# A change to a kernel

A Trainium2 kernel in raw Bass. Each change is traced through the code before it is run; then its result is given, and at the end why.

## The inputs

From the reference program:

~~~python
D_MODEL = 1024
BATCH = 1
SEQ = 512
DEPTH = 1
GRID_W = 64
CTX_LEN = 256
MIX_WIDTH = D_MODEL
FOURIER_HEAD_DIM = 64
FOURIER_WIDTH = MIX_WIDTH // 4
FOURIER_HEADS = FOURIER_WIDTH // FOURIER_HEAD_DIM
SSD_WIDTH = MIX_WIDTH - FOURIER_WIDTH
SSD_HEAD_DIM = 64
SSD_HEADS = SSD_WIDTH // SSD_HEAD_DIM
SSD_GROUPS = 4
SSD_STATE = 128
GROUP_STATE = SSD_GROUPS * SSD_STATE
CONV_WIDTH = 3
CHUNK = 128
D_FF = 2816
N_MOD = 9
MACARON_WEIGHT = 0.5
EPS = 1e-6
CONV_DIM = GROUP_STATE + SSD_WIDTH + GROUP_STATE
PROJ_WIDTH = FOURIER_WIDTH + SSD_WIDTH + CONV_DIM + 2 * SSD_HEADS
DEPTH_2 = 2
HEAD_DIM = 64
BLOCK = 128
ROPE_THETA = 10000.0
FOX_HEADS = 8
DSA_HEADS = 8
IDX_HEADS = 4
IDX_DIM = 64
DSA_TOPK_MAX = 256
RET_HEADS = 8
SWA_Q_HEADS = 8
SWA_KV_HEADS = 2
SWA_WINDOW = 128
N_BRANCH = 4
BRANCH_WIDTH = 8 * HEAD_DIM
N_IN = sum(COL_SIZES)
_drawn_inputs = setup_inputs
def setup_inputs(seed=0):
    out = dict(first_inputs(seed))
    for name, value in second_inputs(seed + 1).items():
        if name != "x":
            out[name + "_2"] = value
    return out
def setup_inputs(seed=0):
    import zlib
    import numpy as np
    out = dict(_drawn_inputs(seed))
    spreads = {}
    factors = {'conv_b': 2.938,
     'd_skip': 3.075,
     'forget_bias_2': 40.416,
     'ret_norm_2': 6.945,
     'attn_sinks_2': 97.107,
     'ffn_norm_2': 3.054,
     'conv_b_2': 5.849,
     'final_norm_2': 21.71}
    for name, (base, spread) in spreads.items():
        noise = np.random.default_rng([zlib.crc32(name.encode()), seed]).standard_normal(out[name].shape)
        drawn = base * np.exp(spread * noise) if base else spread * noise
        out[name] = jnp.asarray(drawn.astype(out[name].dtype))
    for name, factor in factors.items():
        out[name] = (out[name] * factor).astype(out[name].dtype)
    return out
~~~

## The kernel

This version passes the check below. Parts that the changes do not touch are left out, as marked.

~~~python
from contextlib import ExitStack
import numpy as np
import concourse.bass as bass
from concourse import mybir
F32 = mybir.dt.float32
F32R = mybir.dt.float32r
ALU = mybir.AluOpType
ACT = mybir.ActivationFunctionType
AX = mybir.AxisListType
D = 1024
L = 512
LC = 256
# ... lines 13 to 24 left out
        s.append((key, tuple(pieces), 0, 8, sum(p[3] for p in pieces)))
# ... lines 26 to 92 left out
    at, where, out = 0, {}, []
# ... lines 94 to 162 left out
PLAIN = (0, 7, 9)
GAINS = [(6, 1, 1, "n1pre", None),
# ... lines 165 to 169 left out
HEADS = {"A": dict(order=0), "B": dict(order=1), "D": dict(order=2)}
PAIRS = [(t, j) for t in range(4) for j in range(4)]
def span(kind, j):
# ... lines 173 to 178 stand in the diff
    def step(self, kind, cost=0.0, **kw):
        self.items.append((dict(kind=kind, **kw), cost))
    def spent(self, cost):
        if self.tail:
            self.items.append((self.tail.pop(0), cost))
# ... lines 184 to 193 left out
    def fm(self, name, i, key, ver, N, nk=8, **kw):
# ... lines 195 to 218 left out
    def narrow(self, name, key, ver, N, M, **kw):
# ... lines 220 to 222 left out
        self.late.append(dict(kind="back", t=t))
    def lin(self, name, count, key, ver, N, nk=8, at=0, **kw):
        for m in range(count):
            t = self.fm(name, at + m, key, ver, N, nk, **kw)
            self.settle()
            self.step("evac", t=t)
    def tm(self, name, count, key, ver, nb, **kw):
        for c0 in range(count):
            tiles, k = [dict(name=name, i=c0, tb=tb, ver=ver, **kw) for tb in range(nb)], 0
            while k < 8:
                c = self.begin(key)
                _, _, _, w, n = self.stream[c]
                for tb in range(nb):
                    t = tiles[tb]
                    t["N"], t["c"] = n, c
                    for q in range(w):
                        self.step("mt", t=t, c=c, q=q, k=k + q, first=k + q == 0, last=k + q == 7,
                                  done=q == w - 1 and tb == nb - 1)
                        self.spent(3 * n / 2400.0)
                    if k + w == 8:
                        self.step("evac", t=t)
                k += w
    def rope(self, name, count, key, at=0, **kw):
        for m in range(at, at + count):
            t = self.fm(name, m, key, kw["ver"], L, l=kw["l"])
            self.flush()
            self.step("evac", t=t)
            self.tail = [None] * 4 + [dict(kind="rope", t=t, part=0), None, dict(kind="rope", t=t, part=1)]
# ... lines 251 to 271 left out
def do(kind, **kw):
    return dict(kind=kind, **kw)
# ... lines 274 to 285 left out
def schedule():
    stream, at, S = plan(), [0], []
    def fore():
        return Fore(stream, at)
    def ffn(f, key, ver, N, norm, conv=None):
        F = fore()
        for g in range(2):
            for j in range(11):
                jj = 11 * g + j
                first = ("fg", "fu", "fg") if f == 0 else ("fg", "fu")
# ... lines 296 to 316 left out
    first, main = [s for s in main[:done + 1] if s["kind"] != "gap"], main[done + 1:]
# ... lines 318 to 343 left out
    last, F.next = F.next, []
# ... lines 345 to 360 left out
    last, F.late = F.late + [do("turn", s="c", m=9)], []
# ... lines 362 to 366 left out
    B = [do("h0", g=0, d=0), do("h0", g=0, d=1)] + last + [do("h0", g=1, d=0), do("h0", g=1, d=1)]
# ... lines 368 to 398 left out
    B = []
    for h in range(14):
        k = h // 2 - 1
        if h == 3:
            B, scan = B + scan, []
        if h % 2 and k >= 0:
            B += [do("eb", k=k), do("u1", k=k)]
        if h < 12:
            B, scan = B + ([] if h else [do("bc", h=0)]) + [do("es", h=h)] + scan[:4], scan[4:]
        if h < 11:
            B.append(do("bc", h=h + 1))
        if 0 < h < 13:
            B, scan = B + [do("md", h=h - 1)] + scan[:3], scan[3:]
# ... lines 412 to 422 left out
    tiles = [dict(name="wo", i=m, N=L, ver=("mix",), c=whole + m) for m in range(3)]
# ... lines 424 to 454 left out
    for l in range(2):
        H = ("pn", 5 + 2 * l)
        def branch(F, n, o):
            for m in range(0, 8, 2):
# ... lines 459 to 466 left out
                for j in range(2):
                    t = dict(name="br", i=m + j, N=L, ver=("y", l, o), o=o, l=l, j=j, c=c)
                    for k in range(4):
                        F.step("mb", t=t, c=c, j=j, k=k, first=k == 0, last=k == 3, done=j == 1 and k == 3)
                        F.spent(3 * L / 2400.0)
                    F.step("evac", t=t)
# ... lines 473 to 480 stand in the diff
                    + [do("st", l=l, j=j, r=r) for r in range(16)] + [do("sl", l=l, j=j)])
# ... lines 482 to 499 left out
        B, last = select(1) + select(2) + select(3)[:9], select(3)[9:]
        S += weave(F, [do("gap")] * 6 + [do("wi", l=l), do("fg1", l=l), do("gap")] + B[:8] + [do("fg2", l=l)] + B[8:], 1.0)
        rounds = heads("A")
        for k, step in enumerate(last):
# ... lines 504 to 523 left out
        S += weave(F, heads("D"), 0.245) + [do("takey", l=l, o=2, t=t) for t in range(4)]
        F = fore()
        F.lin("gc", 4, "gc", H, L, l=l)
# ... lines 527 to 533 stand in the diff
        F = fore()
# ... lines 535 to 570 left out
    "pool_lo": ("lop",), "pool_rope": ("rp",),
# ... lines 572 to 578 stand in the diff
        assert event not in at, event
        at[event] = count[sem]
    def take():
        for _ in range(6):
            b = turn[0] % 6
            turn[0] += 1
            if not held[b]:
                held[b] = True
                return b
        raise AssertionError("no bank")
    def brief():
        b = take()
        held[b] = False
        return b
# ... lines 593 to 597 left out
    for s in S:
# ... lines 599 to 612 left out
                split(s["c"] + 2)
        elif k in ("mm", "mt", "mb"):
            t = s["t"]
            if s["first"]:
                t["bank"] = take()
            if s["done"]:
                mark("chunk", s["c"])
                if s["last"]:
                    t["full"] = ("chunk", s["c"])
            elif s["last"]:
                t["full"] = ("tm", t["name"], t.get("l"), t["i"], t["tb"]) if k == "mt" else ("br", t["l"], t["o"], t["i"])
# ... lines 624 to 874 left out
        elif k == "fg2":
            s["bank"] = brief()
            l = s["l"]
            mark("fF", l)
            mark("nF", l)
# ... lines 880 to 889 stand in the diff
        elif k == "sp2":
            for p in range(2):
                mark("pr", s["a"], s["l"], 2 * s["w"] + p)
        elif k == "s2":
            s["bank"] = [brief(), brief()]
            for p in range(2):
                u = (s["a"], s["l"], 2 * s["w"] + p)
                mark("tp", *u)
# ... lines 898 to 906 stand in the diff
                u = (s["l"], s["j"], s["h"] + p)
# ... lines 908 to 957 left out
    def wait_ge(self, sem, value):
        if self.met.get(sem.name, 0) < value:
            self.met[sem.name] = value
            self.e.wait_ge(sem, value)
def program(nc, WS, AW, CB, XT, CT, FW, PR, CN, OUT):
    STEPS, STREAM = schedule()
    VALUE = number(STEPS, STREAM)
    OFF, _ = offsets(STREAM)
# ... lines 966 to 973 left out
    for st in STEPS:
# ... lines 975 to 978 left out
    def at_byte(where, shape, dt=F32):
        names[0] += 1
        return place(f"b{names[0]}", shape, dt, where)
# ... lines 982 to 1003 left out
    HH = fixed.get([128, 8, L], F32R)
    HL = fixed.get([128, 8, L], F32R)
# ... lines 1006 to 1012 left out
    RQ = fixed.top
    Q = [fixed.get([128, 512]) for _ in range(11)]
# ... lines 1015 to 1019 left out
    HC, LW = r.get([128, 8, LC], F32R), r.get([128, 8, LC], F32R)
# ... lines 1021 to 1057 left out
    cs, cmb, blk = r.get([128, 1024]), r.get([128, 768]), r.get([128, 128])
    MG = r.get([128, 8, L])
    yf, yh, yl = r.get([128, 4, L]), r.get([128, 4, L], F32R), r.get([128, 4, L], F32R)
    Q1, Q2, K1, V1 = (r.get([128, 4, L]) for _ in range(4))
    KB_, VB_ = r.get([128, 2, L]), r.get([128, 4, 76])
# ... lines 1063 to 1068 stand in the diff
    DMAS = (["d_par", "d_io", "d_sel", "d_x0", "d_x1", "d_cx", "d_masks", "d_strips", "d_dd", "d_fw", "d_tab0", "d_tab1", "d_cs", "d_half0", "d_half1", "d_cm",
# ... lines 1070 to 1073 left out
    def n(*event):
        return s[SEM_OF[event[0]]], VALUE[event]
    def up(*event):
        sem = SEM_OF[event[0]]
        tally[sem] = tally.get(sem, 0) + 1
        assert tally[sem] == VALUE[event], event
        return s[sem]
# ... lines 1081 to 1086 left out
    def pv(name, i=0, w=1):
        return par[:, PAT[name] + i:PAT[name] + i + w]
    def lo_event(c):
        return ("lov" if ("lov", c) in VALUE else "lop", c)
    def upto(strip, j, lo, w, ofs=0):
# ... lines 1092 to 1105 left out
    sz, uf = yx[:, 0:6, :], yx[:, 6:8, :].rearrange("p a (b n) -> p (a b) n", b=2)
# ... lines 1107 to 1115 left out
    strip = flat_mg[:, 0:900]
# ... lines 1117 to 1123 stand in the diff
                  (("qi", 2), ("ki", 2), ("kd", 2), ("qb", 4), ("qd", 4), ("kc", 4), ("qc", 4)) for i in range(w)]
# ... lines 1125 to 1128 left out
    gain_step = {g[0]: k for k, g in enumerate(GAINS)}
# ... lines 1130 to 1162 left out
        return Q[4] if name in ("dt", "cdt") else Q[2]
# ... lines 1164 to 1169 left out
    def sp_program():
        sp = nc.sync
        at = Waits(sp)
# ... lines 1173 to 1181 left out
        for st in STEPS:
# ... lines 1183 to 1250 left out
            elif k == "out":
                i = st["i"]
                at.wait_ge(*n("o", i))
                sp.dma_start(OUT[:, 512 * i:512 * i + 512], Q[i if i < 6 else i + 1][:, :]).then_inc(s["d_out"], 16)
        at.wait_ge(s["d_out"], 128)
    def pe_program():
        pe = nc.tensor
        at = Waits(pe)
        freed = [None] * 8
        def bank_of(b):
            if freed[b] is not None:
                at.wait_ge(*n(*freed[b]))
            return PB[b]
        def source(ver, k):
# ... lines 1265 to 1276 left out
            if ver[0] == "mg":
                at.wait_ge(*n("mgl", ver[1], k))
                return HH, HL
            at.wait_ge(*n("yl", ver[1], ver[2], k))
            return yh, yl
        def three(out, a, b, first, last):
            pe.matmul(out, a[0], b[0], start=first, stop=False)
            pe.matmul(out, a[0], b[1], start=False, stop=False)
            return pe.matmul(out, a[1], b[0], start=False, stop=last)
        for st in STEPS:
            k = st["kind"]
            if k in ("mm", "mt", "mb"):
                t, c, x = st["t"], st["c"], st["k"]
                b = bank_of(t["bank"]) if st["first"] else PB[t["bank"]]
                at.wait_ge(*n(*lo_event(c)))
                hi, lo = source(t["ver"], x)
                wh, wl, N = whi[c % NS], wlo[c % NS], t["N"]
                if k == "mm":
                    rows = t.get("M", 128)
                    q = rows * st["q"]
                    p = three(b[0:rows, 0:N], (wh[:, q:q + rows], wl[:, q:q + rows]), (hi[:, x, 0:N], lo[:, x, 0:N]),
                              st["first"], st["last"])
                elif k == "mt":
                    q, a = N * st["q"], 128 * t["tb"]
                    p = three(b[:, 0:N], (hi[:, x, a:a + 128], lo[:, x, a:a + 128]), (wh[:, q:q + N], wl[:, q:q + N]),
                              st["first"], st["last"])
                else:
                    q = 256 * x + 128 * st["j"]
                    p = three(b[:, :], (wh[:, q:q + 128], wl[:, q:q + 128]), (hi[:, x, :], lo[:, x, :]),
                              st["first"], st["last"])
                if st["done"]:
                    p.then_inc(up("chunk", c), 1)
                elif st["last"]:
                    p.then_inc(up(*t["full"]), 1)
                if st["last"]:
                    freed[t["bank"]] = t["freed"]
            elif k in ("nadd", "nfin"):
                nid = st["nid"]
                i = 7 if k == "nfin" else st["i"] - 1
                if (nid in PLAIN and i >= 0) or i >= 6:
# ... lines 1317 to 1322 left out
                    first = i == (0 if nid in PLAIN else 6)
# ... lines 1324 to 1336 left out
            elif k == "idle":
                w = whi[st["c"] % NS]
                at.wait_ge(*n("hi", st["c"]))
# ... lines 1340 to 1352 left out
            elif k == "turn":
                m = st["m"]
                b = bank_of(st["bank"])
                if st["s"] == "x":
                    at.wait_ge(*n("cv3", "xb", m + 4))
                    o, nb = Q[(m + 4) % 4], 4
                else:
                    at.wait_ge(*n("cv3", "cx", m))
                    o, nb = Q[(14 + m) % 4], 2
# ... lines 1362 to 1517 left out
            elif k == "s1":
                a, l, (t, j) = st["a"], st["l"], PAIRS[st["w"]]
                lo, hi = span(a, j)
                w = hi - lo
                qT, kT, _, kof, _ = heads_of[a]
                for p in range(2):
# ... lines 1524 to 1529 left out
                    else:
                        at.wait_ge(*n("rope", "qb" if a == "B" else "qd", l, t))
                        at.wait_ge(*n("rope", "ki" if a == "B" else "kd", l, 1 if a == "B" else h // 4))
                        pe.matmul(b[:, 0:w], qT[rows, t, 128 * j:128 * j + 128], kT[rows, kof(h), lo:hi], start=True,
                                  stop=True).then_inc(up("s1", a, l, u), 1)
                if a == "A":
                    at.wait_ge(*n("nfl", l))
                    for p in range(2):
                        h, u, rows = 2 * t + p, 2 * st["w"] + p, slice(64 * p, 64 * p + 64)
                        pe.matmul(PB[st["bank"][p]][:, 0:w], selr[rows, 12 * p + h:12 * p + h + 1].to_broadcast([64, 128]), nFs[rows, lo:hi],
                                  start=False, stop=True).then_inc(up("s1", a, l, u), 1)
                for p in range(2):
                    freed[st["bank"][p]] = ("t1", a, l, 2 * st["w"] + p)
            elif k == "s2":
                a, l = st["a"], st["l"]
                lo, hi = span(a, PAIRS[st["w"]][1])
                for p in range(2):
                    u = 2 * st["w"] + p
                    b = bank_of(st["bank"][p])
                    at.wait_ge(*n("pr", a, l, u))
                    for i in range((hi - lo) // 128):
                        m = pe.transpose(b[:, 128 * i:128 * i + 128], Lg[u % 6][:, 128 * i:128 * i + 128], ident)
                    m.then_inc(up("tp", a, l, u), 1)
# ... lines 1553 to 1576 stand in the diff
                w = 128 * (j + 1)
                at.wait_ge(*n("rope", "ki", l, 0))
                for p in range(2):
                    h, rows = st["h"] + p, slice(64 * p, 64 * p + 64)
                    b = bank_of(st["bank"][p])
# ... lines 1582 to 1584 left out
            elif k == "c1":
# ... lines 1586 to 1589 left out
                for p in range(2):
                    u, rows = 2 * st["w"] + p, slice(64 * p, 64 * p + 64)
                    b = bank_of(st["bank"][p])
                    pe.matmul(b[:, 0:w], K1[rows, t, 128 * i:128 * i + 128], Q2[rows, t, 128 * i:512], start=True,
                              stop=True).then_inc(up("c1", l, u), 1)
                    freed[st["bank"][p]] = ("c1v", l, u)
            elif k == "c2":
# ... lines 1597 to 1605 left out
                m.then_inc(up("c2", l, st["w"]), 1)
                if i == 3:
                    freed[yb] = ("ra1", l, t)
            elif k == "rn1":
                l, t = st["l"], st["t"]
# ... lines 1611 to 1623 stand in the diff
        at = Waits(act)
        def split(j):
# ... lines 1626 to 1629 left out
            act.activation(whi[j % NS][:, 0:nk * w], raw[j % NR][:, 0:nk * w], ACT.Copy).then_inc(up("hi", j), 1)
        def pair_rows(x):
            act.activation(pick[:, :, :].rearrange("p d (c o) -> p d c o", c=2),
                           selr[:, :].rearrange("p (d c o) -> p d c o", d=2, o=1)[:, :, 2 * x:2 * x + 2, :].bitcast(
                               F32).to_broadcast([128, 2, 2, 64]), ACT.Copy).then_inc(up("ep", x), 1)
        for st in STEPS:
            k = st["kind"]
            if k == "init":
                act.dma_start(par[:, :], PR).then_inc(s["d_par"], 16)
                act.dma_start(io[:, :], CN[:, 0:256]).then_inc(s["d_io"], 16)
                act.dma_start(Q[0][:, 0:24], CN[:, 256:280]).then_inc(s["d_sel"], 16)
# ... lines 1641 to 1655 left out
            elif k == "evac":
# ... lines 1657 to 1663 left out
                if name in ("fg", "fu"):
# ... lines 1665 to 1677 left out
                    if cv is not None:
                        half = 0 if name == "fg" else 1
                        ch = i + 22 * half
                        act.activation(q[:, 0:N], b[:, 0:N], ACT.Identity, bias=pv("cb2", cv * 44 + ch),
                                       scale=pv("cw2", cv * 132 + 88 + ch)).then_inc(up("tapa", f, i, half), 1)
# ... lines 1683 to 1688 left out
                    else:
                        at.wait_ge(*n("fm", f, i))
                        act.activation(hh[:, i % 11, 0:N], q[:, 0:N], ACT.Copy).then_inc(up("hh", f, i), 1)
                elif name == "fd":
                    if t["g"] == 0 and t["conv"] is None:
# ... lines 1694 to 1696 left out
                        act.activation(yc[:, i, :] if f == 1 else yx[:, i, :], b[:, 0:N], ACT.Copy).then_inc(
                            up("y0", f, i), 1)
                elif name in ("xb", "cx"):
# ... lines 1700 to 1704 left out
                    o, ch = Q[x % 4], i if name == "xb" else 4 + i
                    act.activation(o[:, 0:N], b[:, 0:N], ACT.Identity, bias=pv("conv_b", ch),
                                   scale=pv("conv_w", 14 + ch)).then_inc(up("cv1", name, i), 1)
                elif name == "z":
                    if i < 5:
                        at.wait_ge(*n("h0p", 3, 1))
                    act.activation(sz[:, i, :], b[:, :], ACT.Tanh, scale=0.5).then_inc(up("z1", i), 1)
                elif name == "uf":
                    act.activation(uf[:, t["tb"], :], b[:, 0:256], ACT.Copy).then_inc(up("uf", t["tb"]), 1)
                elif name == "wo":
                    act.activation(yx[:, i, :], b[:, :], ACT.Copy).then_inc(up("wo", i), 1)
                elif name in ROPES:
                    x = rope_order.index((name, l, i))
                    if x % 22 >= 2:
                        at.wait_ge(*n("rope", *rope_order[x - 2]))
                    act.activation(Q[x % 2][:, :], b[:, :], ACT.Copy).then_inc(up("ra", name, l, i), 1)
                elif name in ("qa", "ka"):
                    act.activation((Q1 if name == "qa" else K1)[:, i, :], b[:, :], ACT.Copy).then_inc(
                        up("qk", name, l, i), 1)
                elif name in NARROW:
# ... lines 1725 to 1732 left out
                    rows = t["M"]
# ... lines 1734 to 1740 stand in the diff
                    o = t["o"]
                    if o == 0:
                        at.wait_ge(*n("nfl", l))
                        act.activation(MG[:, i, :], b[:, :], ACT.Tanh, scale=0.5).then_inc(up("gt", l, o, i), 1)
                    else:
# ... lines 1746 to 1751 left out
                        act.activation(Q[i % 2][:, :], b[:, :], ACT.Tanh, scale=0.5).then_inc(up("gt", l, o, i), 1)
                elif name == "gc":
                    at.wait_ge(*n("s1", "D", l, 31))
# ... lines 1755 to 1912 left out
            elif k == "gn5":
# ... lines 1914 to 1918 left out
                act.activation(HH[:, 2 + 3 * hf + o, :], sz[:, 3 * hf + o, :], ACT.Copy).then_inc(up("gh", hf, o), 1)
            elif k == "layer":
# ... lines 1921 to 1928 left out
                act.dma_start(blk[:, :], CN[:, CAT["blk"]:CAT["blk"] + 128]).then_inc(s["d_blk"], 16)
                act.dma_start(strip, CN[:, CAT["sf"]:CAT["sf"] + 900]).then_inc(s["d_strip"], 16)
            elif k == "fg2":
# ... lines 1932 to 1938 stand in the diff
                    h, u = 2 * t + p, 2 * st["w"] + p
                    q, sx = Lg[u % 6], stat[:, u, :]
                    at.wait_ge(*n("mx", a, l, u))
                    m = act.activation(q[:, 0:hi - lo], q[:, 0:hi - lo], ACT.Exp, bias=sx[:, 1:2], accum_out=sx[:, 2:3])
                    if a == "D":
                        m = act.activation(sx[:, 3:4], pv("sink", 8 * l + h), ACT.Exp, bias=sx[:, 1:2])
# ... lines 1945 to 1963 stand in the diff
                        at.wait_ge(*n("yl", l, o - 1, 3))
                    act.activation(yf[:, t, :], PB[6 + t % 2][:, :], ACT.Copy).then_inc(up("y", l, a, t), 1)
            elif k == "sq":
                l, j = st["l"], st["j"]
                for p in range(2):
# ... lines 1969 to 1973 left out
                    act.activation(Q[6 + x % 5][:, 0:128 * (j + 1)], PB[st["bank"][p]][:, 0:128 * (j + 1)],
# ... lines 1975 to 1992 stand in the diff
                    up("rl1", l, t), 1)
                at.wait_ge(*n("rl1", l, t))
                act.activation(rr[:, :], rr[:, :], ACT.Exp, scale=-0.5).then_inc(up("rl2", l, t), 1)
            elif k == "takey":
# ... lines 1997 to 2001 left out
                if o == 0:
                    at.wait_ge(*n("s1", "A", l, 31))
                else:
                    at.wait_ge(*n("chunk", BR[l, o - 1]))
                act.activation(yh[:, t, :], yf[:, t, :], ACT.Copy).then_inc(up("yh", l, o, t), 1)
            elif k == "mg":
# ... lines 2008 to 2010 left out
                act.activation(HH[:, i, :], MG[:, i, :], ACT.Copy, scale=0.5).then_inc(up("mgh", l, i), 1)
    def dve_program():
        dve = nc.vector
        at = Waits(dve)
# ... lines 2015 to 2038 left out
        def low(p, i):
            N, slots = PN[p]["N"], p_slots(p)
            q, hi, lo = slots[i % len(slots)], HC if p in (1, 3) else HH, LW if p in (1, 3) else HL
# ... lines 2042 to 2057 left out
        for st in STEPS:
# ... lines 2059 to 2075 left out
            elif k == "evac":
# ... lines 2077 to 2079 left out
                if name in ("fg", "fu"):
                    f, cv = t["f"], t["conv"]
                    q = Q[i % 2] if name == "fg" else Q[2 + i % 3]
                    if cv is not None:
                        half = 0 if name == "fg" else 1
# ... lines 2085 to 2145 left out
            elif k == "back":
                name = st["t"]["name"]
                if name in ("dt", "cdt"):
                    dst, nb = (dt, 4) if name == "dt" else (cdt, 2)
                    at.wait_ge(*n("bk", name, None))
                    dve.tensor_tensor(dst[:, :, :], PB[st["bank"]][:, 0:24 * nb].rearrange("p (i h) -> p i h", i=nb),
                                      pv("dtb", 0, 24).rearrange("p (o h) -> p o h", o=1).to_broadcast([128, nb, 24]),
                                      ALU.add).then_inc(up(name), 1)
# ... lines 2154 to 2171 left out
                    dve.tensor_scalar(mod[:, p, :], PB[st["bank"]][:, 0:2], pv("ada_b", p), None, ALU.add).then_inc(
                        up("ada", x), 1)
# ... lines 2174 to 2187 left out
            elif k == "gain":
                i, x, which, gname, half = GAINS[st["k"]]
# ... lines 2190 to 2266 left out
                own(dve.tensor_tensor(acol[:, :, :], PB[st["bank"]][:, 0:96].rearrange("p (i h) -> p i h", i=4),
                                      acol[:, :, :], ALU.subtract))
# ... lines 2269 to 2302 left out
                    p = dve.tensor_tensor(o, o, PB[st["bank"][y]][:, 0:384], ALU.add)
# ... lines 2304 to 2325 left out
                    p = dve.tensor_tensor(arhl[x:x + 12, :], PB[st["bank"]][x:x + 12, :], arhl[x:x + 12, :].bitcast(F32),
                                          ALU.subtract)
# ... lines 2328 to 2331 left out
                dve.tensor_tensor(HL[:, m, :], PB[st["bank"]][:, :], HH[:, m, :].bitcast(F32), ALU.subtract).then_inc(
                    up("fx", m), 1)
# ... lines 2334 to 2343 left out
                    p = dve.tensor_tensor(by_block(M[h % 4][:, d, :]), by_block(PB[st["bank"][d]][:, :]),
                                          acol_of[:, d, :, h:h + 1].to_broadcast([128, 4, 128]), ALU.min)
# ... lines 2346 to 2360 left out
                own(dve.tensor_tensor(a, a, PB[st["bank"][0]][:, :], ALU.mult))
                dve.tensor_tensor(b, b, PB[st["bank"][1]][:, :], ALU.mult).then_inc(up("yo", x), 1)
# ... lines 2363 to 2375 left out
            elif k == "gn5":
# ... lines 2377 to 2379 left out
                dve.tensor_tensor(HL[:, t, :], sz[:, t - 2, :], HH[:, t, :].bitcast(F32), ALU.subtract).then_inc(
                    up("gx", hf, o), 1)
            elif k == "wi":
                l = st["l"]
                at.wait_ge(*n("vt", "vb", l))
                dve.tensor_scalar(wi[:, :, :], VB_[:, :, 64:68], 0.0625, None, ALU.mult).then_inc(up("wi", l), 1)
            elif k == "fg1":
                l = st["l"]
                at.wait_ge(*n("vt", "vb", l))
# ... lines 2389 to 2399 left out
            elif k == "fg2":
                l = st["l"]
                at.wait_ge(*n("fF", l))
                dve.tensor_scalar(nF, PB[st["bank"]][:, :], 8.0, None, ALU.mult).then_inc(up("nF", l), 1)
                at.wait_ge(*n("nF", l))
                at.wait_ge(*n("nfh", l))
# ... lines 2406 to 2412 stand in the diff
                at.wait_ge(s["d_cm"], 16 * (l + 1))
                if a == "A":
# ... lines 2415 to 2417 left out
                elif a == "B":
# ... lines 2419 to 2422 left out
                for p in range(2):
# ... lines 2424 to 2427 left out
                    elif a != "A":
                        at.wait_ge(*n("tp", {"B": "A", "D": "B"}[a], l, before6(u)))
                    else:
                        at.wait_ge(*n("sc", l, 3, 3))
                    at.wait_ge(*n("s1", a, l, u))
                    dve.tensor_tensor_reduce(Lg[u % 6][:, 0:w], PB[st["bank"][p]][:, 0:w], mk, 0.125, -3e38, ALU.add, ALU.max,
                                             sx[:, 0:1]).then_inc(up("t1", a, l, u), 1)
                    at.wait_ge(*n("t1", a, l, u))
                    if a == "D":
                        dve.tensor_scalar(sx[:, 1:2], sx[:, 0:1], pv("sink", 8 * l + h), -1.0, ALU.max, ALU.mult).then_inc(
# ... lines 2438 to 2440 left out
            elif k == "sp2":
                a, l = st["a"], st["l"]
                lo, hi = span(a, PAIRS[st["w"]][1])
# ... lines 2444 to 2483 left out
            elif k == "c1":
                l, (t, i) = st["l"], PAIRS[st["w"]]
                w = 512 - 128 * i
                for p in range(2):
                    h, u = 2 * t + p, 2 * st["w"] + p
                    at.wait_ge(s[f"d_dh{h % 4}"], 16 * (2 * l + h // 4 + 1))
                    if u >= 6:
                        at.wait_ge(*n("c2", l, u // 2 - 3))
                    else:
                        at.wait_ge(*n("tp", "D", l, before6(u)))
                    at.wait_ge(*n("c1", l, u))
                    dve.tensor_tensor(Lg[u % 6][:, 0:w], PB[st["bank"][p]][:, 0:w], dh[h % 4][:, 0:w], ALU.mult).then_inc(
                        up("c1v", l, u), 1)
# ... lines 2497 to 2508 stand in the diff
                if o == 3:
                    at.wait_ge(*n("gv", l, t))
                    at.wait_ge(*n("yc", l, t))
                    dve.scalar_tensor_tensor(yf[:, t, :], yf[:, t, :], 0.5, Q1[:, t, :], ALU.mult, ALU.mult).then_inc(
# ... lines 2513 to 2515 left out
                dve.tensor_tensor(yl[:, t, :], yf[:, t, :], yh[:, t, :].bitcast(F32), ALU.subtract).then_inc(
                    up("yl", l, o, t), 1)
            elif k == "mg":
                l, i = st["l"], st["i"]
                at.wait_ge(*n("mgh", l, i))
                dve.scalar_tensor_tensor(HL[:, i, :], MG[:, i, :], 0.5, HH[:, i, :].bitcast(F32), ALU.mult,
                                         ALU.subtract).then_inc(up("mgl", l, i), 1)
# ... lines 2523 to 2530 left out
        at = Waits(pool)
        before = [None]
# ... lines 2533 to 2545 left out
        for st in STEPS:
# ... lines 2547 to 2579 left out
    for (_, pieces, k0, nk, n), at in zip(stream, off):
        if at in done:
# ... lines 2582 to 2585 left out
        for name, i, c0, w in pieces:
# ... lines 2587 to 2617 left out
~~~

## The check

Each version is built for the chip and then run in the instruction-level simulator with its race detector on. The run must end, and the outputs must be finite and agree with the reference within bounds. A version can fail by a data race, a semaphore race, a deadlock, NaN or inf, wrong values, a read of memory that it has not written, or a refusal by the build. The simulator fills memory that was never written with NaN and refuses most reads of bytes that still belong to an earlier tile.

## Change 1, to the kernel above

~~~diff
--- before.py
+++ after.py
@@ -173,6 +173,12 @@
     if kind == "D":
         return (0, 128) if j == 0 else (128 * j - 128, 128 * j + 128)
     return 0, 128 * (j + 1)
+def key_blocks(kind, half):
+    if half == 0:
+        return [(0, 0, 256), (1, 128, 256)]
+    if kind == "D":
+        return [(2, 0, 256), (1, 0, 128), (3, 128, 256)]
+    return [(0, 0, 256), (1, 0, 256), (2, 0, 256), (3, 128, 256)]
 class Fore:
     def __init__(self, stream, at):
         self.stream, self.at, self.items, self.tail, self.late, self.next = stream, at, [], [], [], []
@@ -473,8 +479,10 @@
         def heads(kind):
             out = []
             for k in range(len(PAIRS) + 4):
-                out.append([do(s, a=kind, l=l, w=w) for s, w in (("s3", k - 4), ("s2", k - 3), ("s1", k), ("sp2", k - 2))
-                            if 0 <= w < len(PAIRS)])
+                step = [do("s3", a=kind, l=l, w=(k - 5) // 2)] if k >= 5 and k % 2 else []
+                step += [do(s, a=kind, l=l, w=w) for s, w in (("s1", k), ("s2", k - 3), ("s1v", k), ("sp2", k - 2))
+                         if 0 <= w < len(PAIRS)]
+                out.append(step)
             return out
         def select(j):
             return ([do("sq", l=l, j=j, h=h) for h in (0, 2)] + [do("sm", l=l, j=j)]
@@ -527,7 +535,8 @@
         branch(F, 3, 2)
         B = []
         for k in range(len(PAIRS) + 2):
-            B.append([do(c, l=l, w=w) for c, w in (("c2", k - 2), ("c1", k)) if 0 <= w < len(PAIRS)])
+            B.append([do("c2", l=l, w=w) for w in ((k - 3, k - 2) if k % 2 and k > 2 else ())]
+                     + [do("c1", l=l, w=w) for w in (k,) if w < len(PAIRS)])
             if k >= 2 and (k - 2) % 4 == 3:
                 B += [do("rn1", l=l, t=(k - 2) // 4), do("rn2", l=l, t=(k - 2) // 4)]
         S += weave(F, B, 0.35) + [do("takey", l=l, o=3, t=t) for t in range(4)]
@@ -572,7 +581,7 @@
 }
 SEM_OF = {e: s for s, es in SIGNALS.items() for e in es}
 def number(S, stream):
-    at, count, held, turn, row_bank, part_bank, ada_bank = {}, {}, [False] * 6, [0], {}, {}, {}
+    at, count, held, turn, row_bank, part_bank, ada_bank, score_bank = {}, {}, [False] * 6, [0], {}, {}, {}, {}
     def mark(*event):
         sem = SEM_OF[event[0]]
         count[sem] = count.get(sem, 0) + 1
@@ -880,10 +889,13 @@
             mark("nfh", l)
             mark("nfl", l)
         elif k == "s1":
-            s["bank"] = [brief(), brief()]
+            s["bank"] = score_bank[s["w"] % 2] = [brief(), brief()]
+            for p in range(2):
+                mark("s1", s["a"], s["l"], 2 * s["w"] + p)
+        elif k == "s1v":
+            s["bank"] = score_bank[s["w"] % 2]
             for p in range(2):
                 u = (s["a"], s["l"], 2 * s["w"] + p)
-                mark("s1", *u)
                 mark("t1", *u)
                 mark("mx", *u)
                 mark("ex", *u)
@@ -898,9 +910,8 @@
                 mark("pt", *u)
         elif k == "s3":
             mark("s3", s["a"], s["l"], s["w"])
-            t, j = PAIRS[s["w"]]
-            if j == 3:
-                mark("y", s["l"], s["a"], t)
+            if s["w"] % 2:
+                mark("y", s["l"], s["a"], s["w"] // 2)
         elif k == "sq":
             s["bank"] = [brief(), brief()]
             for p in range(2):
@@ -1063,6 +1074,7 @@
     m8 = [None] + [r.get([128, 128 * (j + 1)]) for j in range(1, 4)]
     KD_, VD_ = r.get([128, 2, L]), r.get([128, 4, 128])
     Q11 = r.get([128, 512])
+    Pt = [at_byte(RQ + 4096 + 4096 * x, [128, 4, 256]) for x in range(2)]
     r = Region(RM)
     stat, wi, top2 = r.get([128, 32, 5]), r.get([128, 4, 4]), r.get([128, 2, 8])
     PB = [ctx.enter_context(nc.psum_tensor(f"ps{i}", [128, 512], F32)) for i in range(8)]
@@ -1117,7 +1129,7 @@
     lf = flat_mg[:, 1024:1056].rearrange("p (a b) -> p a b", a=4)
     ltmp = flat_mg[:, 1056:1184].rearrange("p (i a b) -> p i a b", i=4, a=4)
     nF, lfs, nFs = flat_mg[:, 1536:2048], flat_mg[:, 2048:2560].rearrange("p (a b) -> p a b", a=4), yh[:, 0, :]
-    Lg, Pt = [Q[5 + x] for x in range(6)], [Q[2], Q[3], Q[4], Q11]
+    Lg, Rt = [Q11] + [Q[6 + x] for x in range(5)], [Q[2], Q[3], Q[4], Q[5]]
     dh = [KB_[:, 0, :], KB_[:, 1, :], KD_[:, 0, :], KD_[:, 1, :]]
     ropes = {"qi": Q2, "ki": KB_, "kd": KD_, "qb": Q2, "qd": Q1, "kc": K1, "qc": Q2}
     rope_order = [(nm, l, i) for l in range(2) for nm, w in
@@ -1553,24 +1565,22 @@
                     freed[st["bank"][p]] = ("pt", a, l, u)
             elif k == "s3":
                 a, l, w = st["a"], st["l"], st["w"]
-                t, j = PAIRS[w]
-                lo, hi = span(a, j)
+                t, half = w // 2, w % 2
                 _, _, vt, _, vof = heads_of[a]
-                b = bank_of(6 + t % 2) if j == 0 else PB[6 + t % 2]
+                b = PB[6 + t % 2] if half else bank_of(6 + t % 2)
                 if a == "A":
                     at.wait_ge(*n("v", "va", l, 1, 3))
                 else:
                     at.wait_ge(*n("vt", "vb" if a == "B" else "vd", l))
-                at.wait_ge(*n("pt", a, l, 2 * w))
-                at.wait_ge(*n("pt", a, l, 2 * w + 1))
-                nb = (hi - lo) // 128
-                for i in range(nb):
+                at.wait_ge(*n("pt", a, l, 4 * w + 3))
+                parts = key_blocks(a, half)
+                for x, (i, c0, c1) in enumerate(parts):
                     for p in range(2):
                         v = vof(2 * t + p)
-                        m = pe.matmul(b[64 * p:64 * p + 64, 128 * j:128 * j + 128], vt[:, lo // 128 + i, v:v + 64],
-                                      Pt[(2 * w + p) % 4][:, 128 * i:128 * i + 128], start=(i == 0), stop=(i == nb - 1))
+                        m = pe.matmul(b[64 * p:64 * p + 64, 256 * half + c0:256 * half + c1], vt[:, i, v:v + 64],
+                                      Pt[p][:, i, c0:c1], start=(x == 0), stop=(x == len(parts) - 1))
                 m.then_inc(up("s3", a, l, w), 1)
-                if j == 3:
+                if half:
                     freed[6 + t % 2] = ("y", l, a, t)
             elif k == "sq":
                 l, j = st["l"], st["j"]
@@ -1611,13 +1621,13 @@
                 b = bank_of(st["bank"])
                 at.wait_ge(s["d_blk"], 16 * (l + 1))
                 at.wait_ge(*n("ra1", l, t))
-                pe.matmul(b[:, :], blk[:, :], Pt[t % 2][:, :], start=True, stop=True).then_inc(up("rm1", l, t), 1)
+                pe.matmul(b[:, :], blk[:, :], Rt[t % 2][:, :], start=True, stop=True).then_inc(up("rm1", l, t), 1)
                 freed[st["bank"]] = ("rd", l, t)
             elif k == "rn2":
                 l, t = st["l"], st["t"]
                 b = bank_of(st["bank"])
                 at.wait_ge(*n("rs2", l, t))
-                pe.matmul(b[:, :], blk[:, :], Pt[t % 2][:, :], start=True, stop=True).then_inc(up("rm2", l, t), 1)
+                pe.matmul(b[:, :], blk[:, :], Rt[t % 2][:, :], start=True, stop=True).then_inc(up("rm2", l, t), 1)
                 freed[st["bank"]] = ("rl1", l, t)
     def act_program():
         act = nc.scalar
@@ -1734,7 +1744,7 @@
                     act.activation(narrow_at(name)[0:rows, 0:N], b[0:rows, 0:N], ACT.Copy).then_inc(up("nt", name, l), 1)
                 elif name in ("va", "vc"):
                     if name == "vc":
-                        at.wait_ge(*n("s3", "A", l, 15))
+                        at.wait_ge(*n("s3", "A", l, 7))
                     act.activation(V1[:, t["tb"], 256 * i:256 * i + N], b[:, 0:N], ACT.Copy).then_inc(
                         up("v", name, l, i, t["tb"]), 1)
                 elif name == "gt":
@@ -1932,7 +1942,7 @@
                 l = st["l"]
                 at.wait_ge(*n("nF", l))
                 act.activation(nFs, nF, ACT.Copy).then_inc(up("nfh", l), 1)
-            elif k == "s1":
+            elif k == "s1v":
                 a, l, (t, j) = st["a"], st["l"], PAIRS[st["w"]]
                 lo, hi = span(a, j)
                 for p in range(2):
@@ -1945,19 +1955,22 @@
                     m.then_inc(up("ex", a, l, u), 1)
             elif k == "s2":
                 a, l, w = st["a"], st["l"], st["w"]
-                lo, hi = span(a, PAIRS[w][1])
+                j = PAIRS[w][1]
+                lo, hi = span(a, j)
                 if w >= 2:
-                    at.wait_ge(*n("s3", a, l, w - 2))
+                    at.wait_ge(*n("s3", a, l, w // 2 - 1))
                 elif a != "A":
-                    at.wait_ge(*n("s3", {"B": "A", "D": "B"}[a], l, 15))
+                    at.wait_ge(*n("s3", {"B": "A", "D": "B"}[a], l, 7))
+                c = 128 * (j % 2)
                 for p in range(2):
                     u = 2 * w + p
                     at.wait_ge(*n("tp", a, l, u))
-                    act.activation(Pt[u % 4][:, 0:hi - lo], PB[st["bank"][p]][:, 0:hi - lo], ACT.Copy).then_inc(
+                    act.activation(Pt[p][:, lo // 128:hi // 128, c:c + 128],
+                                   PB[st["bank"][p]][:, 0:hi - lo].rearrange("p (i n) -> p i n", n=128), ACT.Copy).then_inc(
                         up("pt", a, l, u), 1)
             elif k == "s3":
-                a, l, (t, j) = st["a"], st["l"], PAIRS[st["w"]]
-                if j == 3:
+                a, l, t = st["a"], st["l"], st["w"] // 2
+                if st["w"] % 2:
                     o = HEADS[a]["order"]
                     at.wait_ge(*n("s3", a, l, st["w"]))
                     if o > 0:
@@ -1975,18 +1988,18 @@
                                    ACT.Relu).then_inc(up("rl", l, j, h), 1)
             elif k == "rn1":
                 l, t = st["l"], st["t"]
-                rr, d = Pt[t % 2], Pt[2 + t % 2]
+                rr, d = Rt[t % 2], Rt[2 + t % 2]
                 at.wait_ge(*n("c2", l, 4 * t + 3))
                 if t >= 2:
                     at.wait_ge(*n("yc", l, t - 2))
                 else:
-                    at.wait_ge(*n("s3", "D", l, 15))
+                    at.wait_ge(*n("s3", "D", l, 7))
                 act.activation(rr[:, :], PB[6 + t % 2][:, :], ACT.Copy).then_inc(up("ra1", l, t), 1)
                 at.wait_ge(*n("rd", l, t))
                 act.activation(rr[:, :], d[:, :], ACT.Square).then_inc(up("rs2", l, t), 1)
             elif k == "rn2":
                 l, t = st["l"], st["t"]
-                rr = Pt[t % 2]
+                rr = Rt[t % 2]
                 act.preload_act_table_set(LN_EXP)
                 at.wait_ge(*n("rm2", l, t))
                 act.activation(rr[:, :], PB[st["bank"]][:, :], ACT.Ln, bias=eps[:, :], scale=1.0).then_inc(
@@ -2406,7 +2419,7 @@
                 for x in (32, 96):
                     p = dve.tensor_tensor(nFs[x:x + 8, :], nF[x:x + 8, :], nFs[x:x + 8, :].bitcast(F32), ALU.subtract)
                 p.then_inc(up("nfl", l), 1)
-            elif k == "s1":
+            elif k == "s1v":
                 a, l, (t, j) = st["a"], st["l"], PAIRS[st["w"]]
                 lo, hi = span(a, j)
                 w = hi - lo
@@ -2497,12 +2510,12 @@
             elif k == "rn1":
                 l, t = st["l"], st["t"]
                 at.wait_ge(*n("rm1", l, t))
-                dve.tensor_tensor(Pt[2 + t % 2][:, :], Pt[t % 2][:, :], PB[st["bank"]][:, :], ALU.subtract).then_inc(
+                dve.tensor_tensor(Rt[2 + t % 2][:, :], Rt[t % 2][:, :], PB[st["bank"]][:, :], ALU.subtract).then_inc(
                     up("rd", l, t), 1)
             elif k == "rn2":
                 l, t = st["l"], st["t"]
                 at.wait_ge(*n("rl2", l, t))
-                dve.scalar_tensor_tensor(yf[:, t, :], Pt[2 + t % 2][:, :], pv("rn", 4 * l + t), Pt[t % 2][:, :], ALU.mult,
+                dve.scalar_tensor_tensor(yf[:, t, :], Rt[2 + t % 2][:, :], pv("rn", 4 * l + t), Rt[t % 2][:, :], ALU.mult,
                                          ALU.mult).then_inc(up("yc", l, t), 1)
             elif k == "takey":
                 l, o, t = st["l"], st["o"], st["t"]
~~~

### Trace

1. The hunks in order.
- `key_blocks(kind, half)`: new list of (key block, column range) for two query blocks.
- `heads`: `s3` now once per two pairs, at odd k. PE order becomes s1(k), s2(k-3), where it was s2(k-3), s1(k). New `s1v` step for ACT and DVE.
- c phase: `c2` issued two at a time on odd k.
- `number`: `score_bank`; `s1` marked apart from `t1`, `mx`, `ex`; eight `s3` marks per kind, where there were 16.
- `Pt` becomes two [128,4,256] tiles at RQ+4096 and RQ+8192. `Lg` is Q11, Q6..Q10. `Rt` is Q2..Q5.
- PE `s3`: 256-column matmuls into PB[6 + t % 2].
- `rn1`, `rn2`: renamed to `Rt`. ACT/DVE `s1` becomes `s1v`. `s2` writes a strided Pt. The s3 waits move from 15 to 7.

2. Addresses. `RQ = fixed.top` is followed by eleven [128,512] fp32 tiles of 2048 bytes. Pt[0] covers 4096..8192, which is Q2 and Q3; Pt[1] covers 8192..12288, which is Q4 and Q5. Lg no longer uses Q5 and takes Q11, which the old Pt[3] held. Lg[1..5] stay Q6..Q10, so `Q[6 + x % 5]` in `sq` meets the same slots. There is no overlap between Lg and Pt.

3. Does s3 read only written Pt blocks? Causal half 0: j=0 writes block 0, columns 0:128; j=1 writes blocks 0,1, columns 128:256. The parts (0,0,256), (1,128,256) match. Half 1: j=2 writes blocks 0..2 in 0:128, and j=3 writes blocks 0..3 in 128:256; the list matches. D half 1: j=2 spans 128..384 (blocks 1,2) and j=3 spans 256..512 (blocks 2,3); (2,0,256), (1,0,128), (3,128,256) match. No stale block is read.

4. PSUM accumulation in s3. The first part of each half covers all 256 columns with start set; later parts add into subsets. By the Trainium skill's PSUM page, start clears bits over the bank and written quadrants but not data. Half 1's start therefore leaves half 0's finished columns intact, and p=0 and p=1 write different quadrants. The stop flag on a subset has no hardware effect there. Values hold.

5. Pt reuse. s2(w) waits `n("s3", a, l, w // 2 - 1)` for w>=2. For w=2, s3(0) is issued first at k=5, the same round as s2(2). It needs `pt` 3, from s2(1) at k=4. Last trip: s2(15) at k=18, s3(7) at k=19, waiting `pt` 31. Changing kind waits s3 7, and `rn1` for t<2 waits s3 D 7. This closes without a cycle.

6. Numbering. `s1` is PE's; `t1`, `mx`, `ex` are marked in s1v in the order DVE and ACT issue them. `score_bank[w % 2]` is set and read in one round. `y` comes at odd w, at k=2w+5=4t+7, the same round as before. Counts agree.

7. c phase. c2(0,1) at k=3, c2(2,3) at k=5, c2(14,15) at k=17. c1v(u) waits c2(u//2-3): c1(4) needs c2(1), done at k=3; c1(5) needs c2(2), issued ahead of c1(5). rn1 at k=5 needs c2(3), issued there. k=16 gives an empty list; the body of `weave` is left out.

8. Is the swapped PE order safe over banks? s1(k) now takes two banks and leaves `freed` at ("t1", a, l, 2k+p); s2(k-3) follows and takes two more. DVE's t1(u) overwrites Lg[u % 6]. Its u>=6 branch is left out, but the slot held unit u-6 and the printed sibling branch waits `tp` of `before6(u)`. t1(2k) thus needs tp(2k-6), which is s2(k-3), p=0, now behind s1(k) on PE.
With six free banks, s1 has b0,b1 and s2 has b2,b3: no cycle. With three free x,y,z, s1 has x,y and s2 has z,x. The transpose into z fires tp(2k-6), t1(2k) follows, and x frees. That also runs.

9. With only two free banks x,y: `take` skips held banks, so s1(k) gets x,y and s2(k-3) gets x,y again. PE in s2 p=0 executes `bank_of(x)` and waits t1(2k). DVE's t1(2k) waits tp(2k-6). That increment is the transpose PE has not reached. This is a closed cycle for any k from 3 to 15. In the old order s2(k-3) came first and s1(k) waited only for `pt` of k-3, which ACT could deliver, so two free banks sufficed.

10. Can four banks be held during a heads round? `tm` issues all `nb` tiles at each k; `first=k + q == 0` makes every tile take a bank at the start, and evac comes only at `k + w == 8`. V1 has four token blocks, and `n("v", "va", l, 1, 3)` shows tb reaching 3, so nb is 4. From the first matmuls to the evacs, four of six banks are held.

11. Which rounds meet it? `va` must precede A's s3. `vc` evac waits `n("s3", "A", l, 7)` on in-order ACT, so it comes after A's last s3. c1/c2's printed F holds gc and branch 3 only, and c2 needs vc's V1. So vc sits between A's end and D's end, in a Fore stream woven with heads of B or D, unless it falls past the rounds of a weave. One vc group is 32 mt steps of 3*256/2400 = 0.32 µs, about 10 µs, and there are two groups. The lines naming its place are left out, so a round with k>=3 inside it is likely rather than shown.

12. The ACT side of that round gives no escape: pt(k-3) waits tp(2k-6), also behind the stalled PE, and ex(k) waits mx(k), behind t1. Nothing else frees x or y.

13. Weighing. Addresses, block lists, accumulation and renamed waits close. The remaining fault is the s1-before-s2 order with two free banks: a deterministic cycle of PE waiting on t1 and DVE waiting on tp. It depends on a vc group overlapping a B or D round, which the structure makes probable. The forecast is a deadlock; if vc lies outside the rounds, the version should pass, its riskiest access, the Pt rewrite, being closed by the s3 wait of step 5.

Verdict before the run: it deadlocks (chance of passing: 36 in 100).

### Result

The version deadlocked.

~~~text
DeadlockException: Deadlock detected!
simulate(): machine quiescent with 12 timeline(s) still parked — deadlock:
  Core 0: PE waits for DVE, DVE waits for PE.
  Core 0: PE is stuck at I-16020 (EventSemaphore, just before kernel.py:1563): dve_max (Sem170) is 104 and must be >= 105. DVE I-33417 (ISA, kernel.py:2446) would add 1, but comes 2 instructions after I-28314, where DVE is stuck; 279 more instructions would add to it.
  Core 0: DVE is stuck at I-28314 (EventSemaphore, just before kernel.py:2446): pe_turned (Sem112) is 46 and must be >= 47. PE I-16024 (Matmult, kernel.py:1563) would add 1, but comes 4 instructions after I-16020, where PE is stuck; 145 more instructions would add to it.
  Core 0: SP is stuck at I-1386 (EventSemaphore, just before kernel.py:1190): act_hi (Sem116) is 313 and must be >= 314. ACT I-4723 (Activation, kernel.py:1640) would add 1, but comes 5 instructions after I-4714, where ACT is stuck; 308 more instructions would add to it.
  Core 0: PL is stuck at I-32225 (TensorTensor, kernel.py:2557): act_hi (Sem116) is 313 and must be >= 314. ACT I-4723 (Activation, kernel.py:1640) would add 1, but comes 5 instructions after I-4714, wh
~~~

## Trying a fix

Step 9 found it. `dve_max` 104 of 105 is PE's wait in `s2` for `t1`, before its transpose at 1563. `pe_turned` 46 of 47 is DVE's wait for `tp` before 2446. The totals fit B, layer 0, k=10: `t1` of unit 20, `tp` of unit 14.

~~~diff
--- before.py
+++ after.py
@@ -481,5 +481,5 @@
             for k in range(len(PAIRS) + 4):
                 step = [do("s3", a=kind, l=l, w=(k - 5) // 2)] if k >= 5 and k % 2 else []
-                step += [do(s, a=kind, l=l, w=w) for s, w in (("s1", k), ("s2", k - 3), ("s1v", k), ("sp2", k - 2))
+                step += [do(s, a=kind, l=l, w=w) for s, w in (("s2", k - 3), ("s1", k), ("s1v", k), ("sp2", k - 2))
                          if 0 <= w < len(PAIRS)]
                 out.append(step)
~~~

With `s2` of k-3 ahead of `s1` of k, `tp` fires before PE needs the bank that `t1` frees, and `s1` waits at most for `pt`. That needs only an `s3` issued earlier on PE. `score_bank` is still set before `s1v` reads it, and no count changes. The wider `s3` stays. The remaining risk is a fault the deadlock hid, chiefly an unprinted user of Q5 or Q11, or the paired `c2`. Chance of passing: 86 in 100.

The patched version passed the check.

The pass confirms that `s2` ahead of `s1` breaks the cycle; the patched version was not run on a chip. The patch cures it and gives up only the swapped PE order. The c phase already lists `c2` before `c1`. The forecast's "at most for `pt`" holds with two free banks; with three, `s1` can wait for the previous round's `t1`. `pt` also needs `tp`. The unit numbers rest on left-out `SIGNALS` lines.

## Why change 1 failed

The rule that decides it comes from the code's own waits: on an in-order engine, a wait must not depend on an increment that the same engine issues later. `bank_of` and the reuse of `Lg` make the two waits. The old order protected these lines, because each transpose stood ahead of the `s1` whose `t1` needs its slot. A chip would hang on them too (not run).

The trace in hindsight. Steps 8 and 9 decided it and hold: the new PE order is harmless with three or more free banks and closes a cycle with two. Step 8 rested on the left-out `u>=6` branch, which the stuck DVE wait now confirms. Step 11 rested on left-out lines for where `vc` sits. The failing round, likely in kind B, fits a four-bank `tm` group there, but the message names no tile, and the patched version passes with `tm` untouched. It keeps the new `Pt`, block lists and renamed waits of steps 2 to 7, so those closings hold in the simulator; only the PE order named in step 1 went back.

To carry over. When a step that takes PSUM banks is moved ahead of one that an earlier slot reuse waits on, count the banks left free while the longest-held tiles are open, and check whether both steps then land in the same banks.
